# A change to a kernel

A Trainium2 kernel in raw Bass. Each change is traced through the code before it is run; then its result is given, and at the end why.

## The inputs

From the reference program:

~~~python
D_MODEL = 1024
BATCH = 1
SEQ = 256
DEPTH = 2
N_HEADS = 8
HEAD_DIM = 64
ATTN_WIDTH = 512
ROPE_DIM = 16
ROPE_THETA = 500000.0
IDX_HEADS = 8
IDX_DIM = 32
IDX_ROPE_DIM = 8
TOPK_MAX = 256
Q_BLOCK = 128
POOL_GROUPS = 4
POOL_GROUP_DIM = 128
POOL_WIDTH = 512
POOL_WINDOWS = (2, 4, 8, 16)
D_FF = 2816
N_EXPERTS = 8
TOP_K_EXPERTS = 2
D_FF_EXPERT = 3584
N_DENSE = (DEPTH + 1) // 2
N_MOE = DEPTH // 2
EPS = 1e-6
IN_SPLIT_SIZES = (ATTN_WIDTH, ATTN_WIDTH, ATTN_WIDTH, IDX_HEADS * IDX_DIM, IDX_DIM, IDX_HEADS, POOL_WIDTH, D_MODEL, D_MODEL)
IN_WIDTH = 4392
kernel_name = 'hybrid_dsa_pool_moe_block'
_drawn_inputs = setup_inputs
def setup_inputs(seed: int = 0) -> dict:
    key = jax.random.key(seed)
    ks = jax.random.split(key, 20)
    def nrm(k, shape, scale):
        return jax.random.normal(k, shape, jnp.float32) * scale
    return {
        'x': nrm(ks[0], (BATCH, SEQ, D_MODEL), 1.0),
        'mix_norm': 1.0 + nrm(ks[1], (DEPTH, D_MODEL), 0.02),
        'w_in': nrm(ks[2], (DEPTH, D_MODEL, IN_WIDTH), D_MODEL ** -0.5),
        'q_norm': 1.0 + nrm(ks[3], (DEPTH, HEAD_DIM), 0.02),
        'k_norm': 1.0 + nrm(ks[4], (DEPTH, HEAD_DIM), 0.02),
        'w_pool': nrm(ks[5], (DEPTH, POOL_GROUPS, POOL_GROUP_DIM, POOL_GROUP_DIM), POOL_GROUP_DIM ** -0.5),
        'pool_scale': 1.0 + nrm(ks[6], (DEPTH, POOL_WIDTH), 0.1),
        'w_attn_proj': nrm(ks[7], (DEPTH, ATTN_WIDTH, D_MODEL), ATTN_WIDTH ** -0.5),
        'w_pool_proj': nrm(ks[8], (DEPTH, POOL_WIDTH, D_MODEL), POOL_WIDTH ** -0.5),
        'w_out': nrm(ks[9], (DEPTH, D_MODEL, D_MODEL), D_MODEL ** -0.5),
        'ffn_norm': 1.0 + nrm(ks[10], (DEPTH, D_MODEL), 0.02),
        'dense_w1': nrm(ks[11], (N_DENSE, D_MODEL, D_FF), D_MODEL ** -0.5),
        'dense_w3': nrm(ks[12], (N_DENSE, D_MODEL, D_FF), D_MODEL ** -0.5),
        'dense_w2': nrm(ks[13], (N_DENSE, D_FF, D_MODEL), D_FF ** -0.5),
        'moe_router': nrm(ks[14], (N_MOE, D_MODEL, N_EXPERTS), D_MODEL ** -0.5),
        'moe_w1': nrm(ks[15], (N_MOE, N_EXPERTS, D_MODEL, D_FF_EXPERT), D_MODEL ** -0.5),
        'moe_w3': nrm(ks[16], (N_MOE, N_EXPERTS, D_MODEL, D_FF_EXPERT), D_MODEL ** -0.5),
        'moe_w2': nrm(ks[17], (N_MOE, N_EXPERTS, D_FF_EXPERT, D_MODEL), D_FF_EXPERT ** -0.5),
    }
def setup_inputs(seed=0):
    import zlib
    import numpy as np
    out = dict(_drawn_inputs(seed))
    spreads = {}
    factors = {'q_norm': 4.132, 'k_norm': 2.883}
    for name, (base, spread) in spreads.items():
        noise = np.random.default_rng([zlib.crc32(name.encode()), seed]).standard_normal(out[name].shape)
        drawn = base * np.exp(spread * noise) if base else spread * noise
        out[name] = __import__('jax').numpy.asarray(drawn.astype(out[name].dtype))
    for name, factor in factors.items():
        out[name] = (out[name] * factor).astype(out[name].dtype)
    return out
~~~

## The kernel

This version passes the check below. Parts that the changes do not touch are left out, as marked.

~~~python
from contextlib import ExitStack
import numpy as np
import concourse.bass as bass
from concourse import mybir
F32 = mybir.dt.float32
FR = mybir.dt.float32r
I32 = mybir.dt.int32
U32 = mybir.dt.uint32
ALU = mybir.AluOpType
ACT = mybir.ActivationFunctionType
AX = mybir.AxisListType
P = 128
D = 1024
S = 256
TT = S // P
KC = D // P
HEADS, HD, ROT = 8, 64, 16
AW = HEADS * HD
IH, IDIM, IROT = 8, 32, 8
IDXW = IH * IDIM + IDIM + IH
TOPK = 64
GROUPS = 4
WINDOWS = (2, 4, 8, 16)
FF = 2816
E = 8
FFE = 3584
EPS = 1e-6
NEG = -1e38
MARK = -3e38
MASKED = -1e30
THETA = 500000.0
SLOTS = 4
LOOK = SLOTS
LEAD = 2
FULL = 2048
HALF = 1024
NB_D = FF // 256
NB_E = FFE // 512
KC_D = FF // P
KC_E = FFE // P
ZCOL = [0, 512, 1024, 1832, 3368, 3880, 2344, 2856]
ZQ, ZK, ZV, ZU, ZGP, ZGA = 0, 1, 2, 3, 4, 6
NZ = 1 + len(ZCOL)
MIX_CHUNKS = 2 + 2 * len(ZCOL) + 4 + 4
DENSE0 = MIX_CHUNKS
LAYER1 = DENSE0 + 2 * NB_D + KC_D
MOE0 = LAYER1 + MIX_CHUNKS
JOB_CHUNKS = 4 * NB_E + KC_E
NJ = 12
FILL0 = 7
C_ID, C_TRI, C_NEG, C_IOTA, C_ONE = 0, 128, 256, 384, 512
C_COS, C_SIN, C_COSI, C_SINI = 640, 656, 672, 680
C_END = 688
def chunk_words(c):
    m = c - (LAYER1 if c >= LAYER1 else 0)
    if m < 2:
        return (KC // 2) * IDXW
    if DENSE0 + 2 * NB_D <= c < LAYER1:
        return HALF
    return FULL
def build(nc, A, out):
    with ExitStack() as ctx:
        def sb(name, shape, dt=F32, where=ctx):
            return where.enter_context(nc.sbuf_tensor(name, shape, dt))
        def sem(name):
            return ctx.enter_context(nc.semaphore(name))
        cst = sb("shape_constants", [P, C_END])
        pcol = sb("param_columns", [P, 40])
        gain = sb("qk_gain", [P, 2, 2, HD])
        st = sb("norm_stats", [P, 4, TT])
# ... lines 71 to 78 left out
        X = sb("x_residual", [P, TT, D])
        hThi = sb("hT_hi", [P, KC, S], FR)
        hTlo = sb("hT_lo", [P, KC, S], FR)
        ident = cst[:, C_ID:C_ID + P]
# ... lines 83 to 96 left out
        PT = sb("probsT", [P, 2, HEADS, P], F32, mixer)
# ... lines 98 to 102 left out
        L = sb("logits", [P, HEADS, S], F32, att)
# ... lines 104 to 128 left out
        xrlo = sb("x_rows_lo", [P, TT, D], FR, moe)
        hehi, helo = hThi[:, :, 0:P], hTlo[:, :, 0:P]
        hidMhi = sb("hiddenM_hi", [P, KC_E, P], FR, moe)
        hidMlo = sb("hiddenM_lo", [P, KC_E, P], FR, moe)
# ... lines 133 to 147 left out
        pick = sb("overflow_pick", [P, NJ - E, E], F32, moe)
        past = sb("past_first_job", [P, TT, E], F32, moe)
        rowe = sb("row_by_expert", [P, TT, E], F32, moe)
        rowc = sb("row_picked", [P, 2, TT, E], F32, moe)
        rowf = sb("row_of_choice_f", [P, 2 * TT], F32, moe)
        rowu = sb("row_of_choice", [P, 2 * TT], U32, moe)
        picke = sb("overflow_experts", [P, NJ - E, E], F32, moe)
        ssq = sb("sumsq_second_half", [P, TT], F32, moe)
# ... lines 156 to 160 left out
        ixf = sb("router_index_f", [P, TT, 8], F32, moe)
        m0 = sb("mask_first", [P, TT, E], F32, moe)
        m1 = sb("mask_second", [P, TT, E], F32, moe)
        pr = sb("gate_probs", [P, 4, TT], F32, moe)
        pm = sb("slot_of_token", [P, TT, E], F32, moe)
# ... lines 166 to 179 left out
        xslot = nc.dram_tensor("x_by_slot", (NJ * P, D), F32).ap()
        yslot = nc.dram_tensor("y_by_slot", (NJ * P, D), F32).ap()
        bank = [ctx.enter_context(nc.psum_tensor(f"bank{i}", [P, 512], F32)) for i in range(8)]
        s_x = [sem(f"x_half_loaded{i}") for i in range(2)]
        s_cst = sem("identity_loaded")
        s_cst2 = sem("constants_loaded")
        s_par = sem("params_loaded")
        s_gn = sem("gains_loaded")
        s_wrl = sem("router_loaded")
        s_pool = [sem(f"pool_weights_loaded{i}") for i in range(2)]
        s_ld = [sem(f"chunk_loaded{i}") for i in range(2 * SLOTS)]
        s_hi = sem("chunk_hi")
        s_lo = sem("chunk_lo")
        s_use = sem("chunk_used")
        s_prt = sem("paramsT_done")
        s_pcol = sem("param_columns_ready")
        s_sq = sem("sumsq_done")
        s_ms = sem("meansq_done")
        s_rms = sem("rms_done")
        s_rs = sem("rstd_ready")
        s_lgs = sem("logits_in_sbuf")
        s_gp = sem("pool_branch_gated")
        s_tr = sem("transposed")
        s_thi = sem("hT_hi_done")
        s_tlo = sem("hT_lo_done")
        s_za = sem("z_evac_act")
        s_idx = sem("index_ready")
        s_idxT = sem("indexT_done")
        s_idxs = sem("indexT_in_sbuf")
        s_dot = sem("index_dots_done")
        s_rel = sem("relu_done")
        s_sc = sem("scores_done")
        s_qms = sem("qk_meansq")
        s_qrm = sem("qk_rms")
        s_qk = sem("qk_roped")
        s_qkT = sem("qkT_done")
        s_qks = sem("qkT_in_sbuf")
        s_lg = sem("qk_products")
        s_mx = sem("row_max_ready")
        s_ex = sem("exp_done")
        s_pt = sem("probsT_done")
        s_pta = sem("probsT_evac_act")
        s_ptd = sem("probsT_evac_dve")
        s_pv = sem("pv_done")
        s_ao = sem("attn_out_ready")
        s_aT = sem("aT_done")
# ... lines 226 to 258 left out
        s_xn = sem("x_scaled")
        s_row = sem("rows_ready")
        s_xsc = sem("x_rows_in_slots")
        s_xg = sem("x_slots_loaded")
# ... lines 263 to 284 left out
        def _(sp):
            def load(c, parts, dyn=0):
                if not (isinstance(dyn, int) and c < SLOTS):
                    sp.wait_ge(s_lo, dyn * SLOTS + (c - SLOTS + 1))
                for dst, src in parts:
                    sp.dma_start(dst, src).then_inc(s_ld[c % SLOTS], 16)
            def k_halves(c, w, rows, col, width):
                t = raw[:, c % SLOTS, 0:4 * width].rearrange("p (k n) -> p k n", n=width)
                v = w[rows:rows + 512, col:col + width].rearrange("(k p) n -> p k n", p=P)
                return [(t[:, 0:2], v[:, 0:2]), (t[:, 2:4], v[:, 2:4])]
            def up_pair(c, w1, w3, half, col):
                t = raw[:, c % SLOTS, :].rearrange("p (k n) -> p k n", n=512)
                rows = slice(half * 512, half * 512 + 512)
                return [(t[:, :, 256 * j:256 * j + 256],
                         w[rows, col].rearrange("(k p) n -> p k n", p=P)) for j, w in enumerate((w1, w3))]
            def down_row(c, w2, row):
                t = raw[:, c % SLOTS, 0:HALF]
                return [(t[:, 512 * j:512 * j + 512], w2[row, 512 * j:512 * j + 512]) for j in range(2)]
            def mixer_loads(l, c):
# ... lines 304 to 309 left out
                def fill_one(c):
                    if FILL0 <= c < FILL0 + len(fill):
                        if c == FILL0:
                            for s in s_x:
                                sp.wait_ge(s, 16)
                        sp.dma_start(fill[c - FILL0], X[:, c % 2, :]).then_inc(s_xz, 16)
                fill = [xslot[P * j:P * j + P, :] for j in range(NJ)] + [yslot[P * j:P * j + P, :] for j in range(E - 1, NJ)]
                for q, col in enumerate(ZCOL):
                    for h in range(2):
                        load(c, k_halves(c, w, 512 * h, col, 512))
# ... lines 320 to 338 left out
            for l in range(2):
                base = l * LAYER1
                mixer_loads(l, base)
                if l == 0:
# ... lines 343 to 350 left out
            def up_chunk(m, e, g):
                t = raw8[m % 8].rearrange("p (k n) -> p k n", n=512)
                v = (w1, w3)[m % 4 // 2][bass.ds(e * D + (m % 2) * 512, 512), bass.ds(g * 512, 512)
                                         ].rearrange("(k p) n -> p k n", p=P)
                for j in range(2):
                    sp.dma_start(t[:, 2 * j:2 * j + 2], v[:, 2 * j:2 * j + 2]).then_inc(s_ld[m % 8], 16)
            def down_chunk(m, e, g):
                sp.dma_start(raw8[m % 8][:, 0:HALF], w2[bass.ds(e * FFE + g * 512 + (m % 4) * P, P), :]
                             ).then_inc(s_ld[m % 8], 32)
            def group(load_chunk, i, e, first, g, more=0):
                for k in range(4):
                    sp.wait_ge(s_lo, i * JOB_CHUNKS + more + (MOE0 + first + k - 8 + 1))
                    load_chunk(first + k, e, g)
            def job_loads(i, e):
                with sp.Fori(0, 2) as it:
                    for u in range(2):
                        group(up_chunk, i, e, 8 + 4 * u, it * 2 + (2 + u), it * 8)
                group(up_chunk, i, e, 24, 6)
                sp.wait_ge(s_xsc, 2 * TT * 16)
                sp.wait_ge(s_g, i * 2 + 2)
                sp.dma_start(xg[:], xslot[bass.ds(i * P + P, P), :]).then_inc(s_xg, 16)
                group(down_chunk, i, e, 28, 0)
                with sp.Fori(0, 3) as it:
                    for u in range(2):
                        group(down_chunk, i, e, 32 + 4 * u, it * 2 + (1 + u), it * 8)
            def store_y(i):
                sp.wait_ge(m_y, i * 2 + (LEAD + 2))
                sp.dma_start(yslot[bass.ds(i * P, P), :], ysb[:]).then_inc(s_ys, 16)
            def next_job(i, e):
                for g in range(2):
                    group(up_chunk, i, e, JOB_CHUNKS + 4 * g, g)
                store_y(i)
# ... lines 383 to 401 left out
            sp.wait_ge(s_ys, njobs * 16)
            sp.nop().then_inc(s_go, 1)
            for nh in range(2):
                for t in range(TT):
# ... lines 406 to 410 left out
        def _(pool):
# ... lines 412 to 423 left out
            pool.wait_ge(s_xz, (2 * NJ - E + 1) * 16)
            pool.wait_ge(s_row, 1)
            for c in range(2):
                for t in range(TT):
                    if c == 0:
                        pool.wait_ge(s_xn, t + 1)
                    pool.indirect_dma_start(xslot, bass.IndirectOffsetOnAxis(rowu[:, c * TT + t:c * TT + t + 1], 0),
                                            xn[:, t, :], None).then_inc(s_xsc, 16)
            pool.wait_ge(s_rg, 1)
# ... lines 433 to 439 left out
        def _(act):
            steps = [0]
            def chain(ins):
                steps[0] += 1
                ins.then_inc(s_act, 1)
                act.wait_ge(s_act, steps[0])
            def split(c, n, dyn=0):
                act.wait_ge(s_ld[c % SLOTS], dyn * 32 + 32 * (c // SLOTS + 1))
                if not (isinstance(dyn, int) and c < SLOTS):
                    act.wait_ge(s_use, dyn * SLOTS + (c - SLOTS + 1))
                act.activation(whi[:, c % SLOTS, 0:n], raw[:, c % SLOTS, 0:n], ACT.Copy).then_inc(s_hi, 1)
            def split_m(m, n, dyn):
                act.wait_ge(s_ld[m % 8], dyn * 32 + 32 * (m // 8 + 1 + (MOE0 // SLOTS if m % 8 < 4 else 0)))
                act.wait_ge(s_use, dyn * 8 + (MOE0 + m - SLOTS + 1))
                act.activation(whi[:, m % SLOTS, 0:n], raw8[m % 8][:, 0:n], ACT.Copy).then_inc(s_hi, 1)
            def ahead(c):
                split(c + LOOK, chunk_words(c + LOOK) if c + LOOK < MOE0 else FULL)
            def hT_hi(te, scale0, js=range(4)):
                for j in js:
                    act.wait_ge(s_tr, 4 * te + j + 1)
                    if scale0 is None:
                        act.activation(hThi[:, 2 * j:2 * j + 2, :], bank[j][:].rearrange("p (k t) -> p k t", t=S),
                                       ACT.Copy).then_inc(s_thi, 1)
                        continue
                    for q in range(2):
                        k = 2 * j + q
                        ins = act.activation(hThi[:, k, :], bank[j][:, q * S:q * S + S], ACT.Copy,
                                             scale=pcol[:, scale0 + k:scale0 + k + 1])
                    ins.then_inc(s_thi, 1)
            def norm(k):
                if k:
                    act.wait_ge(s_xd, 2 * k)
                for t in range(TT):
                    act.activation(xs[:, t, :], X[:, t, :], ACT.Square, accum_out=st[:, 0, t:t + 1]).then_inc(s_sq, 1)
                act.wait_ge(s_ms, k + 1)
                act.activation(st[:, 2, :], st[:, 1, :], ACT.Sqrt).then_inc(s_rms, 1)
            def squares(nh, acc):
                for t in range(TT):
                    act.activation(xs[:, t, 512 * nh:512 * nh + 512], X[:, t, 512 * nh:512 * nh + 512], ACT.Square,
                                   accum_out=acc[:, t:t + 1]).then_inc(s_sq, 1)
            def layer(l, c0):
                def evac(n):
                    act.wait_ge(s_use, c0 + 2 * n + 2)
                    for t in range(TT):
                        src = bank[4 + 2 * (n % 2) + t]
                        dst, src = (zi[:, t, :], src[:, 0:IDXW]) if n == 0 else (zb[:, n - 1, t, :], src[:])
                        act.activation(dst, src, ACT.Sigmoid if n > ZGP else ACT.Copy,
                                       scale=st[:, 3, t:t + 1]).then_inc(s_za, 1)
                def relu(t):
                    nk = P * (t + 1)
                    act.wait_ge(s_dot, 2 * l + t + 1)
                    if t:
                        act.wait_ge(s_sc, 2 * l + 1)
                    for j in range(4):
                        ins = act.activation(L[:, 2 * j:2 * j + 2, 0:nk],
                                             bank[j][:].rearrange("p (c s) -> p c s", s=S)[:, :, 0:nk],
                                             ACT.Relu, scale=IDIM ** -0.5)
                    ins.then_inc(s_rel, 1)
                def exps(t):
                    nk = P * (t + 1)
                    src = L if t else L0
                    dst = Pr if t else L0
                    act.wait_ge(s_mx, 2 * l + t + 1)
                    for h in range(HEADS):
                        ins = act.activation(dst[:, h, 0:nk], src[:, h, 0:nk], ACT.Exp, bias=sx[:, t, 1, h:h + 1],
                                             accum_out=sx[:, t, 2, h:h + 1])
                    ins.then_inc(s_ex, 1)
# ... lines 507 to 556 left out
                for j in range(2):
                    act.wait_ge(s_pp, 2 * l + j + 1)
                    for q in range(2):
                        g = 2 * j + q
                        ins = act.activation(pThi[:, g, :], bank[2 + j][:, q * S:q * S + S], ACT.Copy,
                                             scale=pcol[:, 32 + 4 * l + g:33 + 4 * l + g])
                    ins.then_inc(s_phi, 1)
                ahead(c + 15)
# ... lines 565 to 581 left out
                ahead(c + 20)
                hT_hi(3 * l + 1, None, (0, 1))
                ahead(c + 21)
                hT_hi(3 * l + 1, None, (2, 3))
                ahead(c + 22)
                ahead(c + 23)
                ahead(c + 24)
                hT_hi(3 * l + 2, 16 + 8 * l, (0, 1))
                if l == 0:
                    ahead(c + 25)
                else:
                    act.activation(sq0[:, 0:1], cst[:, C_ONE:C_ONE + 1], ACT.Sqrt)
                    act.wait_ge(s_xd, 5)
                    squares(0, st[:, 0, :])
                hT_hi(3 * l + 2, 16 + 8 * l, (2, 3))
                if l == 0:
                    norm(1)
            for name, r, n in (("mix_norm", 0, 16), ("ffn_norm", 16, 16), ("pool_scale", 32, 8)):
                act.dma_start(prow[r:r + n, :], A[name].rearrange("l (k p) -> (l k) p", p=P)).then_inc(s_par, 16)
            for j, name in enumerate(("q_norm", "k_norm")):
                v = nrow[:].rearrange("o (l j d) -> o l j d", l=2, j=2)
                for l in range(2):
                    act.dma_start(v[:, l, j], A[name][l:l + 1, :]).then_inc(s_gn, 16)
            act.wait_ge(s_cst, 16)
            act.activation(sq0[:, 0:1], ident[:, 0:1], ACT.Copy)
            act.wait_ge(s_pcol, 1)
            hT_hi(0, 0, (0, 1))
            split(0, chunk_words(0))
            hT_hi(0, 0, (2, 3))
            for c in range(1, LOOK):
                split(c, chunk_words(c))
            norm(0)
            act.wait_ge(s_wrl, 16)
            act.activation(wrhi[:], wr[:], ACT.Copy).then_inc(s_wrh, 1)
            layer(0, 0)
            def silu_d(b, q):
                act.wait_ge(s_use, b * 2 + (DENSE0 + 2))
                for t in range(TT):
                    ins = act.activation(hsD[:, q, t, :], bank[4 + 2 * q + t][:, 0:256], ACT.Silu,
                                         scale=st[:, 3, t:t + 1])
                ins.then_inc(s_si, 1)
            def hid_hi_d(b, q):
                act.wait_ge(s_ft, b + 1)
                act.activation(hidDhi[:, bass.ds(b * 2, 2), :] if not isinstance(b, int) else hidDhi[:, 2 * b:2 * b + 2, :],
                               bank[q][:].rearrange("p (k t) -> p k t", t=S), ACT.Copy).then_inc(s_fhi, 1)
            ahead(DENSE0)
            act.wait_ge(s_rs, 2)
            silu_d(0, 0)
# ... lines 630 to 642 left out
            hid_hi_d(NB_D - 1, (NB_D - 1) % 2)
            c = DENSE0 + 2 * NB_D
            with act.Fori(0, 4) as it:
                for k in range(SLOTS):
                    split(c + k + LOOK, HALF, it)
            ahead(c + 16)
            ahead(c + 17)
            ahead(c + 18)
            hT_hi(3, 8, (0, 1))
            ahead(c + 19)
            hT_hi(3, 8, (2, 3))
            ahead(c + 20)
            norm(2)
            ahead(c + 21)
            layer(1, LAYER1)
            act.wait_ge(s_xd, 6)
            for t in range(TT):
                act.activation(xrhi[:, t, :], X[:, t, :], ACT.Copy).then_inc(s_xr, 1)
            squares(1, ssq)
            act.wait_ge(s_ms, 4)
            act.activation(st3[:, 2, 0:TT], st3[:, 1, 0:TT], ACT.Sqrt).then_inc(s_rms, 1)
            ahead(LAYER1 + MIX_CHUNKS - 1)
            def gathered_hi(i):
                for j in range(2):
                    act.wait_ge(s_g, i * 2 + (j + 1))
                    for q in range(4):
                        k = 4 * j + q
                        ins = act.activation(hehi[:, k, :], bank[2 + j][:, q * P:q * P + P], ACT.Copy,
                                             scale=pcol[:, 24 + k:25 + k])
                    ins.then_inc(s_ghi, 1)
            gathered_hi(0)
            act.nop().then_inc(m_y, LEAD)
            act.nop().then_inc(s_ys, 16)
            act.activation(silu0[:, 1:2], cst[:, C_ONE:C_ONE + 1], ACT.Exp)
            act.wait_ge(s_gd, 1)
            act.activation(pr[:, 1, :], pr[:, 0, :], ACT.Exp).then_inc(s_ge, 1)
            act.wait_ge(s_tab, 1)
            final = act.value_load(tabi[0:1, 14:15], min_val=E - 1, max_val=NJ - 2)
            act.activation(silu0[:, 0:1], cst[:, C_ONE:C_ONE + 1], ACT.Silu)
            act.activation(identR[:], ident, ACT.Copy).then_inc(s_idr, 1)
            act.wait_ge(s_rsj, 1)
            def job(i, last=False):
                j8 = i * (JOB_CHUNKS // 8)
                def silu_m(b, first):
                    act.wait_ge(s_use, i * JOB_CHUNKS + b * 4 + (MOE0 + 2))
                    if not first:
                        act.wait_ge(m_ft, i * NB_E + b)
                    act.activation(hsM[:], bank[4][:], ACT.Silu, scale=rs[:, 0:1]).then_inc(m_si, 1)
                def hid_hi_m(b, q):
                    act.wait_ge(m_ft, i * NB_E + b + 1)
                    dst = hidMhi[:, 4 * b:4 * b + 4, :] if isinstance(b, int) else hidMhi[:, bass.ds(b * 4, 4), :]
                    act.activation(dst, bank[q][:].rearrange("p (k t) -> p k t", t=P), ACT.Copy).then_inc(m_fhi, 1)
                def up_block(p, n, more=0, dyn=0, first=False):
# ... lines 696 to 744 left out
        def _(pe):
            def three(dst, ahi, alo, bhi, blo, start, stop):
                pe.matmul(dst, ahi, bhi, start=start, stop=False)
                pe.matmul(dst, ahi, blo, start=False, stop=False)
                return pe.matmul(dst, alo, bhi, start=False, stop=stop)
            def weights(c, n, width):
                s = c % SLOTS
                return [t[:, s, 0:n * width].rearrange("p (k n) -> p k n", n=width) for t in (whi, wlo)]
            def chunk(c, dst, ahi, alo, k0, width, start, stop, dyn=0, tiles=TT, n=4, between=None, rows=None):
                pe.wait_ge(s_hi, dyn * SLOTS + c + 1)
                bhi, blo = weights(c, n, width)
                for t in range(tiles):
                    if t == 1 and between is not None:
                        between()
                    for part, (a, b) in enumerate(((ahi, bhi), (alo, bhi), (ahi, blo))):
                        if t == 0 and part < 2 and rows is not None:
                            pe.wait_ge(rows[part], rows[2])
# ... lines 762 to 768 left out
            def transposes_hT(src, js=range(4)):
                for j in js:
                    for q in range(2):
                        for t in range(TT):
                            ins = pe.transpose(bank[j][:, q * S + t * P:q * S + t * P + P], src(2 * j + q, t), ident)
                    ins.then_inc(s_tr, 1)
            def x_T(k, n):
                if k:
                    pe.wait_ge(s_xd, 2 * k - 1 + n)
                transposes_hT(lambda kc, t: X[:, t, kc * P:kc * P + P], (2 * n, 2 * n + 1))
            def layer(l, c0, first=None):
                def z_block(n, half, between=None):
                    w = IDXW if n == 0 else 512
                    if half == 0 and n >= 2:
                        pe.wait_ge(s_za, 2 * NZ * l + 2 * (n - 1))
                    rows = (s_thi, s_tlo, 12 * l + 2 + 2 * half) if n == 0 else None
                    chunk(c0 + 2 * n + half, [bank[4 + 2 * (n % 2) + t][:, 0:w] for t in range(TT)], hThi, hTlo,
                          4 * half, w, half == 0, half == 1, between=between, rows=rows)
                def dots(t):
                    nk = P * (t + 1)
                    for hc in range(2):
                        for r in range(4):
                            rows = slice(32 * r, 32 * r + 32)
                            ins = pe.matmul(bank[r][:, hc * S:hc * S + nk], qiT[rows, hc, t * P:t * P + P],
                                            kiT[rows, 0:nk], start=True, stop=True)
                    ins.then_inc(s_dot, 1)
                def qk(t):
                    nk = P * (t + 1)
                    for hp in range(4):
                        for p in range(2):
                            rows = slice(64 * p, 64 * p + 64)
                            dst = bank[2 * p + hp // 2][:, (hp % 2) * S:(hp % 2) * S + S] if t else \
                                bank[p][:, hp * P:hp * P + P]
                            ins = pe.matmul(dst, qT[rows, hp, t * P:t * P + P], kT[rows, hp, 0:nk],
                                            start=True, stop=True)
                    ins.then_inc(s_lg, 1)
                def probs_T(t, j):
                    for q in range(2):
                        for h in range(4):
                            src = Pr[:, 4 * q + h, j * P:j * P + P] if t else L0[:, 4 * q + h, :]
                            ins = pe.transpose(bank[2 * ((t + j) % 2) + q][:, h * P:h * P + P], src, ident)
                        ins.then_inc(s_pt, 1)
                def pv(t):
                    for h in range(HEADS):
                        i = (h % 2) * 4 + h // 2
                        for j in range(t + 1):
                            ins = pe.matmul(bank[4 + t][:, h * HD:h * HD + HD], PT[:, j, i, :] if t else PT0[:, i, :],
                                            zb[:, ZV, j, h * HD:h * HD + HD], start=(j == 0), stop=(j == t))
                    ins.then_inc(s_pv, 1)
# ... lines 818 to 884 left out
                def attn_T():
                    pe.wait_ge(s_ao, 2 * (l + 1))
                    for j in range(2):
                        for q in range(2):
                            for t in range(TT):
                                k = 2 * j + q
                                ins = pe.transpose(bank[2 + j][:, q * S + t * P:q * S + t * P + P],
                                                   ao[:, t, k * P:k * P + P], ident)
                        ins.then_inc(s_aT, 1)
                def m_T(n):
                    pe.wait_ge(s_m, 2 * l + n + 1)
                    transposes_hT(lambda kc, t: zb[:, ZGA + kc // 4, t, (kc % 4) * P:(kc % 4) * P + P], (2 * n, 2 * n + 1))
# ... lines 897 to 915 left out
                chunk(c + 3, [bank[6 + t][:] for t in range(TT)], aThi, aTlo, 0, 512, True, True, between=lambda: m_T(0))
                chunk(c + 4, [bank[4 + t][:] for t in range(TT)], hThi, hTlo, 0, 512, True, False, between=lambda: m_T(1),
                      rows=(s_thi, s_tlo, 12 * l + 6))
                chunk(c + 5, [bank[6 + t][:] for t in range(TT)], hThi, hTlo, 0, 512, True, False)
# ... lines 920 to 935 left out
            def hiddenT_d(b, q):
                pe.wait_ge(s_hm, b + 1)
                for f in range(2):
                    for t in range(TT):
                        ins = pe.transpose(bank[q][:, f * S + t * P:f * S + t * P + P],
                                           hsD[:, q, t, f * P:f * P + P], ident)
                ins.then_inc(s_ft, 1)
            def block_d(b, q, c, dyn, prev=True, prev2=True, between=None):
                dst = [bank[4 + 2 * q + t][:] for t in range(TT)]
                chunk(c, dst, hThi, hTlo, 0, 512, True, False, dyn, between=between,
                      rows=None if prev else (s_thi, s_tlo, 10))
                if prev:
                    if prev2:
                        pe.wait_ge(s_flo, b - 2 + LEAD)
                    hiddenT_d(b - 1, 1 - q)
                chunk(c + 1, dst, hThi, hTlo, 4, 512, False, True, dyn, rows=None if prev else (s_thi, s_tlo, 12))
# ... lines 952 to 982 left out
            def keep_busy(n, b):
                for _ in range(n):
                    pe.matmul(bank[b][:], aThi[:, 0, 0:P], aThi[:, 0:2, :], start=True, stop=True)
# ... lines 986 to 1037 left out
            def job(i, last=False):
                jd = JOB_CHUNKS // SLOTS
                def hiddenT_m(b, q):
                    pe.wait_ge(m_hm, i * NB_E + b + 1)
                    for f in range(4):
                        ins = pe.transpose(bank[q][:, f * P:f * P + P], hsM[:, f * P:f * P + P], ident)
                    ins.then_inc(m_ft, 1)
                def up_block(b, dyn, q, first=False):
                    for j in range(2):
                        if not first:
                            pe.wait_ge((m_si, m_hm)[j], i * NB_E + b)
                        for h in range(2):
                            rows = (s_ghi, s_glo, i * 2 + (h + 1)) if first and j == 0 else None
                            chunk(MOE0 + 2 * j + h, [bank[4 + j][:]], hehi, helo, 4 * h, 512, h == 0, h == 1, dyn, tiles=1,
                                  rows=rows)
                        if j == 0 and not first:
                            pe.wait_ge(m_flo, i * NB_E + b - 2 + LEAD)
                            hiddenT_m(b - 1, 1 - q)
# ... lines 1056 to 1069 left out
                for k in range(KC_E):
# ... lines 1071 to 1078 left out
                    pe.wait_ge(s_hi, i * JOB_CHUNKS + c + 1)
                    for part, (h, w) in enumerate(((hidMhi, whi), (hidMlo, whi), (hidMhi, wlo))):
                        if part == 2:
                            pe.wait_ge(s_lo, i * JOB_CHUNKS + c + 1)
# ... lines 1083 to 1099 left out
        def _(dve):
            steps = [0]
            def chain(ins):
                steps[0] += 1
                ins.then_inc(s_dve, 1)
                dve.wait_ge(s_dve, steps[0])
            def split(c, n, dyn=0):
                dve.wait_ge(s_hi, dyn * SLOTS + c + 1)
                s = c % SLOTS
                dve.tensor_tensor(wlo[:, s, 0:n], raw[:, s, 0:n], whi[:, s, 0:n], ALU.subtract).then_inc(s_lo, 1)
            def split_m(m, n, dyn):
                dve.wait_ge(s_hi, dyn * 8 + (MOE0 + m + 1))
                dve.tensor_tensor(wlo[:, m % SLOTS, 0:n], raw8[m % 8][:, 0:n], whi[:, m % SLOTS, 0:n],
                                  ALU.subtract).then_inc(s_lo, 1)
            def ahead(c):
                split(c + LOOK, chunk_words(c + LOOK) if c + LOOK < MOE0 else FULL)
            def hT_lo(te, scale0, js=range(4)):
                for j in js:
                    dve.wait_ge(s_thi, 4 * te + j + 1)
                    if scale0 is None:
                        dve.tensor_tensor(hTlo[:, 2 * j:2 * j + 2, :], bank[j][:].rearrange("p (k t) -> p k t", t=S),
                                          hThi[:, 2 * j:2 * j + 2, :], ALU.subtract).then_inc(s_tlo, 1)
                        continue
                    for q in range(2):
                        k = 2 * j + q
                        ins = dve.scalar_tensor_tensor(hTlo[:, k, :], bank[j][:, q * S:q * S + S],
                                                       pcol[:, scale0 + k:scale0 + k + 1], hThi[:, k, :],
                                                       ALU.mult, ALU.subtract)
                    ins.then_inc(s_tlo, 1)
            def rsqrt(r, rms, ms, t):
                chain(dve.reciprocal(r, rms))
                chain(dve.tensor_tensor(t, r, r, ALU.mult))
                chain(dve.tensor_tensor(t, t, ms, ALU.mult))
                chain(dve.tensor_scalar(t, t, -0.5, 1.5, ALU.mult, ALU.add))
                chain(dve.tensor_tensor(r, r, t, ALU.mult))
            def norm(k):
                dve.wait_ge(s_sq, TT * (k + 1))
                chain(dve.tensor_scalar(st[:, 1, :], st[:, 0, :], 1.0 / D, EPS, ALU.mult, ALU.add))
                dve.nop().then_inc(s_ms, 1)
                dve.wait_ge(s_rms, k + 1)
                rsqrt(st[:, 3, :], st[:, 2, :], st[:, 1, :], st[:, 0, :])
                dve.nop().then_inc(s_rs, 1)
            def rope(v, half, cos, sin, tmp):
                x1, x2 = v[:, :, :, 0:half], v[:, :, :, half:2 * half]
                dve.tensor_tensor(tmp[0], x1, cos, ALU.mult)
                dve.tensor_tensor(tmp[1], x2, sin, ALU.mult)
                dve.tensor_tensor(tmp[2], x2, cos, ALU.mult)
                chain(dve.tensor_tensor(tmp[3], x1, sin, ALU.mult))
                dve.tensor_tensor(x1, tmp[0], tmp[1], ALU.subtract)
                return dve.tensor_tensor(x2, tmp[2], tmp[3], ALU.add)
            def table(off, half, heads):
                v = cst[:, off:off + TT * half].rearrange("p (t o d) -> p t o d", t=TT, o=1)
                return v.broadcast_to([P, TT, heads, half])
            def layer(l, c0):
# ... lines 1154 to 1156 left out
                def tmps(heads, half):
                    n = TT * heads * half
                    return [flat[:, i * n:i * n + n].rearrange("p (t h d) -> p t h d", t=TT, h=heads) for i in range(4)]
                def scores(t):
# ... lines 1161 to 1170 left out
                    chain(dve.tensor_tensor(d, d, cst[:, C_NEG:C_NEG + P], ALU.add))
                    dve.nop().then_inc(s_sc, 1)
                def top8():
                    for t in range(TT):
                        ins = dve.max(m8[:, t, :], work_t[t])
                    chain(ins)
                    for t in range(TT):
                        ins = dve.match_replace(work_t[t], m8[:, t, :], work_t[t], MARK)
                    chain(ins)
                def gain_of(b):
                    g = gain[:, l, b:b + 1, :].broadcast_to([P, TT * HEADS, HD])
                    v = zb[:, b].rearrange("p t (h d) -> p (t h) d", d=HD)
                    chain(dve.tensor_tensor(v, v, g, ALU.mult))
                def rope_of(b):
                    v = zb[:, b].rearrange("p t (h d) -> p t h d", d=HD)
                    return rope(v, ROT // 2, table(C_COS, ROT // 2, HEADS), table(C_SIN, ROT // 2, HEADS),
                                tmps(HEADS, ROT // 2))
                def mask_logits(t):
                    nk = P * (t + 1)
                    src = L[:] if t else L0
                    dve.wait_ge(s_lgs, 6 * l + 2 + 4 * t)
                    ma = madd[:, t * P:t * P + nk].rearrange("p (o s) -> p o s", o=1).broadcast_to([P, HEADS, nk])
                    chain(dve.tensor_tensor(src, src, ma, ALU.add))
                def row_max(t):
                    chain(dve.tensor_reduce(sx[:, t, 0, :], L[:] if t else L0, AX.X, ALU.max))
                    dve.tensor_scalar(sx[:, t, 1, :], sx[:, t, 0, :], -1.0, None, ALU.mult).then_inc(s_mx, 1)
                def gate_pool(nh):
                    dve.wait_ge(s_use, c0 + 2 * NZ + nh + 1)
                    for t in range(TT):
                        v = zb[:, ZGP + nh, t]
                        ins = dve.tensor_tensor(v, v, bank[6 + t][:], ALU.mult)
                    ins.then_inc(s_gp, 1)
                def merge(nh):
                    dve.wait_ge(s_use, c0 + 2 * NZ + 3 + nh)
                    ga, gp = zb[:, ZGA + nh], zb[:, ZGP + nh]
                    for t in range(TT):
                        ins = dve.tensor_tensor(ga[:, t], ga[:, t], bank[4 + 2 * nh + t][:], ALU.mult)
                    chain(ins)
                    dve.tensor_tensor(ga, ga, gp, ALU.add).then_inc(s_m, 1)
                def add_out(nh):
                    dve.wait_ge(s_use, c0 + MIX_CHUNKS - 1 + nh)
                    if l == 0 and nh == 0:
                        dve.wait_ge(s_xz, (2 * NJ - E + 1) * 16)
                    for t in range(TT):
                        v = X[:, t, 512 * nh:512 * nh + 512]
                        ins = dve.tensor_tensor(v, v, bank[4 + 2 * nh + t][:], ALU.add)
                    ins.then_inc(s_xd, 1)
# ... lines 1218 to 1234 left out
                chain(dve.tensor_tensor(flat, zq, zq, ALU.mult))
                chain(dve.tensor_reduce(hs32[:, 2, :], flat.rearrange("p (g d) -> p g d", d=HD), AX.X, ALU.add))
                chain(dve.tensor_scalar(hs32[:, 0, :], hs32[:, 2, :], 1.0 / HD, EPS, ALU.mult, ALU.add))
                dve.nop().then_inc(s_qms, 1)
                ahead(c + 6)
                dve.wait_ge(s_qrm, l + 1)
# ... lines 1241 to 1265 left out
                for j in range(2):
                    dve.wait_ge(s_phi, 2 * l + j + 1)
                    for q in range(2):
                        g = 2 * j + q
                        ins = dve.scalar_tensor_tensor(pTlo[:, g, :], bank[2 + j][:, q * S:q * S + S],
                                                       pcol[:, 32 + 4 * l + g:33 + 4 * l + g], pThi[:, g, :],
                                                       ALU.mult, ALU.subtract)
                    ins.then_inc(s_plo, 1)
# ... lines 1274 to 1299 left out
                hT_lo(3 * l + 1, None, (0, 1))
                merge(1)
                ahead(c + 20)
                hT_lo(3 * l + 1, None, (2, 3))
                ahead(c + 21)
                ahead(c + 22)
                ahead(c + 23)
                add_out(0)
                ahead(c + 24)
                hT_lo(3 * l + 2, 16 + 8 * l, (0, 1))
                add_out(1)
                if l == 0:
                    ahead(c + 25)
                hT_lo(3 * l + 2, 16 + 8 * l, (2, 3))
                if l == 0:
                    norm(1)
            for s in (s_flo, m_flo):
                dve.nop().then_inc(s, LEAD)
            dve.wait_ge(s_prt, 1)
            dve.tensor_copy(pcol[:], bank[6][:, 0:40]).then_inc(s_pcol, 1)
            dve.wait_ge(s_pcol, 1)
            hT_lo(0, 0, (0, 1))
            split(0, chunk_words(0))
            hT_lo(0, 0, (2, 3))
            split(1, chunk_words(1))
            for c in range(2, LOOK):
                split(c, chunk_words(c))
            norm(0)
            dve.wait_ge(s_wrh, 1)
            dve.tensor_tensor(wrlo[:], wr[:], wrhi[:], ALU.subtract).then_inc(s_wrh, 1)
            layer(0, 0)
            def mul_d(b, q):
                dve.wait_ge(s_si, b + 1)
                for t in range(TT):
                    ins = dve.scalar_tensor_tensor(hsD[:, q, t, :], bank[4 + 2 * q + t][:, 256:512],
                                                   st[:, 3, t:t + 1], hsD[:, q, t, :], ALU.mult, ALU.mult)
                ins.then_inc(s_hm, 1)
            def hid_lo_d(b, q):
                dve.wait_ge(s_fhi, b + 1)
                hi, lo = (x[:, 2 * b:2 * b + 2, :] if isinstance(b, int) else x[:, bass.ds(b * 2, 2), :]
                          for x in (hidDhi, hidDlo))
                dve.tensor_tensor(lo, bank[q][:].rearrange("p (k t) -> p k t", t=S), hi, ALU.subtract).then_inc(s_flo, 1)
            ahead(DENSE0)
# ... lines 1343 to 1361 left out
            def add_down(nh):
                for t in range(TT):
                    v = X[:, t, 512 * nh:512 * nh + 512]
                    ins = dve.tensor_tensor(v, v, bank[4 + 2 * t + nh][:], ALU.add)
                ins.then_inc(s_xd, 1)
# ... lines 1367 to 1371 left out
            hT_lo(3, 8, (0, 1))
            dve.wait_ge(s_use, LAYER1)
            add_down(1)
            ahead(c + 19)
# ... lines 1376 to 1378 left out
            ahead(c + 21)
            layer(1, LAYER1)
            dve.wait_ge(s_rt, 1)
            dve.tensor_copy(lgT, bank[4][0:E, 0:S]).then_inc(s_lt, 1)
# ... lines 1383 to 1392 left out
            for t in range(TT):
                dve.tensor_scalar(m0[:, t, :], iota8, ixf[:, t, 0:1], None, ALU.is_equal)
                ins = dve.tensor_scalar(m1[:, t, :], iota8, ixf[:, t, 1:2], None, ALU.is_equal)
            chain(ins)
            chain(dve.tensor_tensor(tmp8[:], m0[:], m1[:], ALU.add))
            dve.nop().then_inc(s_mk, 1)
            def rows_lo(t):
                dve.wait_ge(s_xr, t + 1)
                dve.tensor_tensor(xrlo[:, t, :], X[:, t, :], xrhi[:, t, :], ALU.subtract).then_inc(s_xrl, 1)
# ... lines 1402 to 1414 left out
            chain(dve.scalar_tensor_tensor(ms2, st[:, 0, :], 1.0 / D, ms2, ALU.mult, ALU.add))
            dve.nop().then_inc(s_ms, 1)
            over, cum, rank, one8 = (ov[:, i, :] for i in range(4))
            nq = NJ - E
            dve.wait_ge(s_pos, 2)
            dve.tensor_scalar(over, bank[7][:, 0:E], float(P), None, ALU.is_gt)
            chain(dve.memset(one8, 1.0))
            chain(dve.tensor_tensor_scan(cum, one8, over, 0.0, ALU.mult, ALU.add))
            chain(dve.tensor_tensor(rank, cum, over, ALU.mult))
            dve.tensor_copy(tabf[:, 0:E], iota8)
            dve.memset(tabf[:, NJ:14], 0.0)
            dve.tensor_scalar(tabf[:, 14:15], cum[:, E - 1:E], float(E - 1), None, ALU.add)
            dve.tensor_scalar(tabf[:, 15:16], cum[:, E - 1:E], float(E), None, ALU.add)
            number = cst[:, C_IOTA + 1:C_IOTA + 1 + nq].rearrange("p (q o) -> p q o", o=1).broadcast_to([P, nq, E])
            chain(dve.tensor_tensor(pick[:], ov[:, 2:3, :].broadcast_to([P, nq, E]), number, ALU.is_equal))
            iotas = cst[:, C_IOTA:C_IOTA + E].rearrange("p (o e) -> p o e", o=1)
            dve.tensor_tensor(picke[:], pick[:], iotas.broadcast_to([P, nq, E]), ALU.mult)
            dve.tensor_scalar(past[:], pm[:], float(P), None, ALU.is_ge)
            dve.scalar_tensor_tensor(rowe[:], iotas.broadcast_to([P, TT, E]), float(P), pm[:], ALU.mult, ALU.add)
            chain(dve.scalar_tensor_tensor(one8, iota8, -1.0, rank, ALU.mult, ALU.add))
            dve.tensor_reduce(tabf[:, E:NJ], picke[:], AX.X, ALU.add)
            chain(dve.tensor_scalar(one8, one8, float(E - 2), float(P), ALU.add, ALU.mult))
            chain(dve.tensor_tensor(past[:], past[:], ov[:, 3:4, :].broadcast_to([P, TT, E]), ALU.mult))
            dve.tensor_copy(tabi[:], tabf[:]).then_inc(s_tab, 1)
            chain(dve.tensor_tensor(rowe[:], rowe[:], past[:], ALU.add))
            for c, m in enumerate((m0, m1)):
                ins = dve.tensor_tensor(rowc[:, c], m[:], rowe[:], ALU.mult)
            chain(ins)
            chain(dve.tensor_reduce(rowf[:], rowc[:].rearrange("p c t e -> p (c t) e"), AX.X, ALU.add))
            dve.tensor_copy(rowu[:], rowf[:]).then_inc(s_row, 1)
            def gates():
                dve.wait_ge(s_ge, 1)
                chain(dve.tensor_scalar(pr[:, 2, :], pr[:, 1, :], 1.0, None, ALU.add))
                chain(dve.reciprocal(pr[:, 2, :], pr[:, 2, :]))
                chain(dve.tensor_tensor(pr[:, 3, :], pr[:, 1, :], pr[:, 2, :], ALU.mult))
            def gathered_lo(i):
                for j in range(2):
                    dve.wait_ge(s_ghi, i * 2 + (j + 1))
                    for q in range(4):
                        k = 4 * j + q
                        ins = dve.scalar_tensor_tensor(helo[:, k, :], bank[2 + j][:, q * P:q * P + P],
                                                       pcol[:, 24 + k:25 + k], hehi[:, k, :], ALU.mult, ALU.subtract)
                    ins.then_inc(s_glo, 1)
            gathered_lo(0)
            dve.wait_ge(s_r0, 1)
            chain(dve.tensor_scalar(st3[:, 1:3, TT:TT + 1], bank[6][:, 16:18].rearrange("p (a o) -> p a o", o=1), EPS, None, ALU.max))
            rsqrt(st3[:, 3, :], st3[:, 2, :], st3[:, 1, :], st3[:, 0, :])
            dve.nop().then_inc(s_rs, 1)
            dve.tensor_copy(rs[:], st3[:, 3, TT:TT + 1]).then_inc(s_rsj, 1)
            dve.tensor_tensor(pr[:, 0, :], pr[:, 0, :], st3[:, 3, 0:TT], ALU.mult).then_inc(s_gd, 1)
            split(LAYER1 + MIX_CHUNKS - 1 + LOOK, FULL)
            gates()
            dve.wait_ge(s_tab, 1)
            final = dve.value_load(tabi[0:1, 14:15], min_val=E - 1, max_val=NJ - 2)
            def last_rows():
                row = rowf[:].rearrange("p (c t) -> p c t", t=TT)
                chain(dve.tensor_scalar(lbase[:], tabf[:, 14:15], float(P), None, ALU.mult))
                chain(dve.tensor_scalar(lrel[:], row, lbase[:], None, ALU.subtract))
                dve.tensor_tensor(lpos[:], lrel[:, 0, :], lrel[:, 1, :], ALU.max)
                chain(dve.tensor_scalar(lin[:], lrel[:], 0.0, None, ALU.is_ge))
                for t in range(TT):
                    ins = dve.tensor_scalar(selR[:, t, :], cst[:, C_IOTA:C_IOTA + P], lpos[:, t:t + 1], None, ALU.is_equal)
                ins.then_inc(s_sel, 1)
            def last_gates():
                row = rowf[:].rearrange("p (c t) -> p c t", t=TT)
                for c in range(2):
                    ins = dve.tensor_tensor(lrow[:, c, :], row[:, 1 - c, :], row[:, c, :], ALU.subtract)
                dve.tensor_tensor(egate[:], pr[:, 2:4, :], lin[:], ALU.mult)
                chain(ins)
                chain(dve.tensor_tensor(lrow[:], lrow[:], lin[:], ALU.mult))
                chain(dve.tensor_tensor(lrow[:], lrow[:], row, ALU.add))
                dve.tensor_copy(rowg[:], lrow[:].rearrange("p c t -> p (c t)")).then_inc(s_rg, 1)
                chain(dve.tensor_tensor(lgate[:], egate[:, 0, :], egate[:, 1, :], ALU.add))
                chain(dve.tensor_tensor(egate[:], pr[:, 2:4, :], egate[:], ALU.subtract))
            def job(i, last=False):
                j8 = i * (JOB_CHUNKS // 8)
                def mul_m(b):
                    dve.wait_ge(m_si, i * NB_E + b + 1)
                    dve.wait_ge(s_use, i * JOB_CHUNKS + b * 4 + (MOE0 + 4))
                    dve.scalar_tensor_tensor(hsM[:], bank[5][:], rs[:, 0:1], hsM[:], ALU.mult, ALU.mult).then_inc(m_hm, 1)
                def hid_lo_m(b, q):
                    dve.wait_ge(m_fhi, i * NB_E + b + 1)
                    dve.tensor_tensor(hidMlo[:, 4 * b:4 * b + 4, :], bank[q][:].rearrange("p (k t) -> p k t", t=P),
                                      hidMhi[:, 4 * b:4 * b + 4, :], ALU.subtract).then_inc(m_flo, 1)
                def up_block(b, n):
                    m = 4 * b + LOOK
                    split_m(m, n, j8)
                    split_m(m + 1, n, j8)
                    if b:
                        hid_lo_m(b - 1, (b - 1) % 2)
                    split_m(m + 2, n, j8)
                    mul_m(b)
                    split_m(m + 3, n, j8)
# ... lines 1508 to 1546 left out
def shape_constants():
# ... lines 1548 to 1561 left out
    band = np.zeros((GROUPS, S, S))
    for g, w in enumerate(WINDOWS):
        for t in range(S):
            band[g, max(0, t - w + 1):t + 1, t] = 1.0 / min(t + 1, w)
# ... lines 1566 to 1568 left out
_INS = ["x", "mix_norm", "w_in", "q_norm", "k_norm", "w_pool", "pool_scale", "w_attn_proj", "w_pool_proj", "w_out",
        "ffn_norm", "dense_w1", "dense_w3", "dense_w2", "moe_router", "moe_w1", "moe_w3", "moe_w2"]
def kernel(**inputs):
    import concourse.bacc as _bacc
    from concourse.bass_utils import run_bass_kernel_spmd as _run
    nc = _bacc.Bacc("TRN2", target_bir_lowering=False, num_devices=1)
    arrays = {f"in_{n}": np.ascontiguousarray(inputs[n]) for n in _INS}
    arrays["in_consts"], arrays["in_pool_band"] = shape_constants()
    A = {n[3:]: nc.dram_tensor(n, a.shape, mybir.dt.from_np(a.dtype), kind="ExternalInput").ap()
         for n, a in arrays.items()}
    o = nc.dram_tensor("out_0", (1, S, D), F32, kind="ExternalOutput").ap()
    build(nc, A, o)
    r = _run(nc, [arrays], core_ids=[0])
    return r.results[0]["out_0"]
~~~

## The check

Each version is built for the chip and then run in the instruction-level simulator with its race detector on. The run must end, and the outputs must be finite and agree with the reference within bounds. A version can fail by a data race, a semaphore race, a deadlock, NaN or inf, wrong values, a read of memory that it has not written, or a refusal by the build. The simulator fills memory that was never written with NaN and refuses most reads of bytes that still belong to an earlier tile.

## Change 1, to the kernel above

~~~diff
--- before.py
+++ after.py
@@ -201,6 +201,7 @@
         s_gp = sem("pool_branch_gated")
         s_tr = sem("transposed")
         s_thi = sem("hT_hi_done")
+        s_th1 = sem("hT_hi_second_by_vector")
         s_tlo = sem("hT_lo_done")
         s_za = sem("z_evac_act")
         s_idx = sem("index_ready")
@@ -605,7 +606,9 @@
             act.wait_ge(s_cst, 16)
             act.activation(sq0[:, 0:1], ident[:, 0:1], ACT.Copy)
             act.wait_ge(s_pcol, 1)
-            hT_hi(0, 0, (0, 1))
+            hT_hi(0, 0, (0,))
+            act.wait_ge(s_th1, 1)
+            act.nop().then_inc(s_thi, 1)
             split(0, chunk_words(0))
             hT_hi(0, 0, (2, 3))
             for c in range(1, LOOK):
@@ -661,7 +664,6 @@
             squares(1, ssq)
             act.wait_ge(s_ms, 4)
             act.activation(st3[:, 2, 0:TT], st3[:, 1, 0:TT], ACT.Sqrt).then_inc(s_rms, 1)
-            ahead(LAYER1 + MIX_CHUNKS - 1)
             def gathered_hi(i):
                 for j in range(2):
                     act.wait_ge(s_g, i * 2 + (j + 1))
@@ -671,6 +673,7 @@
                                              scale=pcol[:, 24 + k:25 + k])
                     ins.then_inc(s_ghi, 1)
             gathered_hi(0)
+            ahead(LAYER1 + MIX_CHUNKS - 1)
             act.nop().then_inc(m_y, LEAD)
             act.nop().then_inc(s_ys, 16)
             act.activation(silu0[:, 1:2], cst[:, C_ONE:C_ONE + 1], ACT.Exp)
@@ -1318,6 +1321,11 @@
             dve.wait_ge(s_prt, 1)
             dve.tensor_copy(pcol[:], bank[6][:, 0:40]).then_inc(s_pcol, 1)
             dve.wait_ge(s_pcol, 1)
+            dve.wait_ge(s_tr, 2)
+            for q in range(2):
+                ins = dve.tensor_scalar(hThi[:, 2 + q, :], bank[1][:, q * S:q * S + S], pcol[:, 2 + q:3 + q], None, ALU.mult)
+            ins.then_inc(s_th1, 1)
+            dve.wait_ge(s_th1, 1)
             hT_lo(0, 0, (0, 1))
             split(0, chunk_words(0))
             hT_lo(0, 0, (2, 3))
@@ -1436,12 +1444,6 @@
             chain(dve.tensor_scalar(one8, one8, float(E - 2), float(P), ALU.add, ALU.mult))
             chain(dve.tensor_tensor(past[:], past[:], ov[:, 3:4, :].broadcast_to([P, TT, E]), ALU.mult))
             dve.tensor_copy(tabi[:], tabf[:]).then_inc(s_tab, 1)
-            chain(dve.tensor_tensor(rowe[:], rowe[:], past[:], ALU.add))
-            for c, m in enumerate((m0, m1)):
-                ins = dve.tensor_tensor(rowc[:, c], m[:], rowe[:], ALU.mult)
-            chain(ins)
-            chain(dve.tensor_reduce(rowf[:], rowc[:].rearrange("p c t e -> p (c t) e"), AX.X, ALU.add))
-            dve.tensor_copy(rowu[:], rowf[:]).then_inc(s_row, 1)
             def gates():
                 dve.wait_ge(s_ge, 1)
                 chain(dve.tensor_scalar(pr[:, 2, :], pr[:, 1, :], 1.0, None, ALU.add))
@@ -1456,6 +1458,12 @@
                                                        pcol[:, 24 + k:25 + k], hehi[:, k, :], ALU.mult, ALU.subtract)
                     ins.then_inc(s_glo, 1)
             gathered_lo(0)
+            chain(dve.tensor_tensor(rowe[:], rowe[:], past[:], ALU.add))
+            for c, m in enumerate((m0, m1)):
+                ins = dve.tensor_tensor(rowc[:, c], m[:], rowe[:], ALU.mult)
+            chain(ins)
+            chain(dve.tensor_reduce(rowf[:], rowc[:].rearrange("p c t e -> p (c t) e"), AX.X, ALU.add))
+            dve.tensor_copy(rowu[:], rowf[:]).then_inc(s_row, 1)
             dve.wait_ge(s_r0, 1)
             chain(dve.tensor_scalar(st3[:, 1:3, TT:TT + 1], bank[6][:, 16:18].rearrange("p (a o) -> p a o", o=1), EPS, None, ALU.max))
             rsqrt(st3[:, 3, :], st3[:, 2, :], st3[:, 1, :], st3[:, 0, :])
~~~

### Trace

1. The hunks, in order.
 - A new semaphore `s_th1` is added.
 - On ACT, `hT_hi(0, 0, (0, 1))` becomes `hT_hi(0, 0, (0,))`, a wait on `s_th1`, and a nop that increments `s_thi`.
 - On ACT, `ahead(LAYER1 + MIX_CHUNKS - 1)` moves behind `gathered_hi(0)`. It touches `raw`, `whi` and `s_hi`.
 - On DVE, two `tensor_scalar` read `bank[1]` and write `hThi[:, 2:4, :]`. They are followed by an increment of and a wait on `s_th1`.
 - On DVE, the block that ends in `rowu` and `s_row` moves behind `gathered_lo(0)`.

2. Are the new DVE operands legal and written? `bank[1]` is the only PSUM tensor input, and `pcol[:, 2+q:3+q]` is a [P,1] scalar. The fp32r output goes to SBUF, as `hTlo` already does. `dve.wait_ge(s_tr, 2)` orders both reads after the transposes into bank 1, and `dve.wait_ge(s_pcol, 1)` covers `pcol`. With q = 0, 1 the written columns are k = 2, 3, exactly the former j = 1. The values are bank × column as before. These are legal and complete.

3. Can the readers of `hThi[:, 2:4]` get ahead? DVE waits on `s_th1` itself. PE's first chunk has `rows = (s_thi, s_tlo, 12 * l + 2 + 2 * half)`, which is 2 for half 0. Reaching 2 takes both the j = 0 activation's increment and the nop's, and the nop follows `act.wait_ge(s_th1, 1)`. The value 2 is therefore sound for all four columns. The later totals are unchanged: j = 2, 3 give 3 and 4.

4. Is the value 1 equally sound? DVE's `hT_lo(0, 0, (0, 1))` has, for j = 0, `dve.wait_ge(s_thi, 4 * te + j + 1)`, which is 1, and then reads `hThi[:, 0:2]`. Formerly only the j = 0 activation could bring the semaphore to 1. Now ACT has `ins.then_inc(s_thi, 1)` on the second activation, then `act.wait_ge(s_th1, 1)`, then `act.nop().then_inc(s_thi, 1)`.

5. Does the wait in between drain the activation? `s_th1` comes from DVE, which waited on `s_pcol` and on `s_tr` ≥ 2, and on nothing from ACT's j = 0 activations. The Trainium skill's PSUM page states that a nop is a sequencer instruction, that earlier engine work need only be dispatched, and that an increment on a trailing nop is no completion signal. The nop can thus bring `s_thi` to 1 while k = 0 or 1 is being written. DVE would then subtract an unfinished `hThi[:, 0:2]`. Printed nops such as `dve.nop().then_inc(s_ms, 1)` stand behind `chain`, which waits for completion. No such wait stands here.

6. How likely is it in time? ACT's j = 0 can start at `s_tr` = 1. DVE needs `s_tr` = 2 plus two 256-element PSUM reads, so the activation will usually be finished. The values would probably be right on an ordinary run, but nothing orders the two increments; a detector that separates sequencer from engine would object.

7. Does the moved `ahead` close a cycle? It splits chunk MOE0+3 and waits for `s_use` ≥ MOE0. `gathered_hi(0)` waits for `s_g`. The DVE split of the same chunk already stands behind `gathered_lo(0)`. `gather` is partly left out, but none of its printed lines needs MOE0+3. The wait on `s_use` no longer precedes the writes of `hehi`; `act.wait_ge(s_g, i * 2 + (j + 1))` does, and PE's matmuls complete in program order. No fault shows.

8. Does the moved `rowu` block lose an order? `rowe` and `past` are finished at `chain(dve.tensor_tensor(past[:], ...))`, which stays ahead. `gathered_lo` writes only `helo`. The chains move with the block, and `last_rows` reads `rowf` afterwards. Pool's `wait_ge(s_row, 1)` is merely met later. SP's `sp.wait_ge(s_xsc, 2 * TT * 16)` comes after job 0's up chunks. A cycle would require PE's first gather to depend on `s_row`, which no printed line shows.

9. Weighing. Both moves seem harmless, and the new arithmetic is right. The one fault found is `s_thi` ≥ 1, which either of two unordered increments can meet. Whether it is reported depends on the nop being modelled as the skill describes. The forecast is a semaphore race at that wait, with a pass remaining possible if ACT's increments count as ordered.

Verdict before the run: it fails with a semaphore race (chance of passing: 40 in 100).

### Result

The version failed with a semaphore race.

~~~text
SemaphoreRace: DVE (I-6488) waits for semaphore $129 hT_hi_done >= 1, which can be met by Activation (I-1289) (incremented it to 1) and also by Activation (I-1291) (incremented it to 2): on hardware the wait may pass after either.
~~~

## Trying a fix

Steps 4 and 5 found this. Activation I-1289 is the `j = 0` activation and I-1291 the added nop on `s_thi` ($129); DVE's I-6488 is the wait for 1 in `hT_lo`. ACT must see `s_thi` at 1 before it reaches the nop.

~~~diff
--- before.py
+++ after.py
@@ -608,4 +608,5 @@
             act.wait_ge(s_pcol, 1)
             hT_hi(0, 0, (0,))
+            act.wait_ge(s_thi, 1)
             act.wait_ge(s_th1, 1)
             act.nop().then_inc(s_thi, 1)
~~~

Only the completed activation can now bring `s_thi` to 1, and the nop's increment is ordered after it, so it is safe for DVE's wait. All counts stay the same. The new wait needs only ACT's own earlier activation, so it closes no cycle. The remaining risk is a fault that the first one hid in the moved `ahead` or `rowu` block, whose surroundings are partly left out. Chance of passing: 86 in 100.

The patched version passed the check.

The pass confirms that the nop, held until `s_thi` is 1, no longer races with the activation; the patched version was not run on a chip. The patch cures the fault and keeps every hunk of the change. It gives up only the freedom of ACT's sequencer to run past its unfinished `j = 0` activation. The moved `ahead` and `rowu` blocks passed with it, but neither was tested alone.

## Why change 1 failed

A wait for at least a count races with an increment that it did not count but that can also meet it, unless that increment is ordered after the wait or after the increments that it counted. The message shows the rule at work. The ground is the one from the Trainium skill's PSUM page in step 5.

On a chip the early nop would let `hT_lo` subtract `hThi[:, 0:2]` unfinished; harm is possible, and how likely it is was not measured (not run).

In the kernel before the change both increments rode on activations of one strict-FIFO queue.

The trace in hindsight. Steps 4 and 5 decided it and hold. Step 3's "sound" concerns the value 2 alone and holds too: 2 needs both increments.

The result settles the doubt in step 9: the check does treat the nop's increment as unordered with the activation's. Step 6's timing estimate stays a guess.

Step 7 rested on `gather`, of which no line is printed, where the step calls it partly left out, and step 8 on PE's gather not depending on `s_row`. The patched version keeps both moved blocks and passed, so the simulator found no deadlock or race in them.

To carry over. When an increment moves from an engine instruction to a nop on the same engine, look for readers that wait for a lower value of that semaphore. For each whose wait the nop's increment can also meet, the nop must be ordered after the increments that the reader counts, or after the reader's wait.
